# A change to a kernel

A Trainium2 kernel in raw Bass. Each change is traced through the code before it is run; then its result is given, and at the end why.

## The inputs

From the reference program:

~~~python
D_MODEL = 1024
BATCH = 1
SEQ = 256
DEPTH = 2
CHUNK = 64
Q_BLOCK = 128
N_A_LAYERS = DEPTH // 2
N_B_LAYERS = DEPTH - N_A_LAYERS
DIFF_HEAD_DIM = 64
DIFF_V_DIM = 2 * DIFF_HEAD_DIM
DIFF_HEADS = D_MODEL // DIFF_V_DIM
DIFF_WIDTH = DIFF_HEADS * DIFF_V_DIM
MLA_NOPE_DIM = 128
MLA_ROPE_DIM = 64
MLA_V_DIM = 128
MLA_HEADS = D_MODEL // MLA_V_DIM
MLA_Q_RANK = 384
MLA_KV_RANK = 256
ROPE_BASE = 10000.0
N_EXPERTS = 32
N_GROUPS = 8
TOP_K = 2
EXPERT_FF = 256
NORM_EPS = 1e-5
DEEPNORM_ALPHA = (2 * DEPTH) ** 0.25
DEEPNORM_BETA = (8 * DEPTH) ** -0.25
kernel_name = 'hybrid_diffattn_mla_moe_deepnorm'
_drawn_inputs = setup_inputs
def setup_inputs(seed: int = 0) -> dict:
    key = jax.random.key(seed)
    ks = jax.random.split(key, 19)
    d = D_MODEL
    def nrm(k, shape, scale):
        return jax.random.normal(k, shape, dtype=jnp.float32) * scale
    return {
        'x': nrm(ks[0], (BATCH, SEQ, d), 1.0),
        'diff_w_qkv': nrm(ks[1], (N_A_LAYERS, d, 3 * DIFF_WIDTH), d ** -0.5),
        'diff_lambda': nrm(ks[2], (N_A_LAYERS, 4, DIFF_HEAD_DIM), 0.1),
        'diff_subln_g': 1.0 + nrm(ks[3], (N_A_LAYERS, DIFF_V_DIM), 0.01),
        'diff_w_o': nrm(ks[4], (N_A_LAYERS, DIFF_WIDTH, d), DEEPNORM_BETA * DIFF_WIDTH ** -0.5),
        'mla_w_kv_a': nrm(ks[5], (d, MLA_KV_RANK + MLA_ROPE_DIM), d ** -0.5),
        'mla_kv_norm_g': 1.0 + nrm(ks[6], (MLA_KV_RANK,), 0.01),
        'mla_w_kv_b': nrm(ks[7], (MLA_KV_RANK, MLA_HEADS * (MLA_NOPE_DIM + MLA_V_DIM)), MLA_KV_RANK ** -0.5),
        'mla_w_q_a': nrm(ks[8], (N_B_LAYERS, d, MLA_Q_RANK), d ** -0.5),
        'mla_q_norm_g': 1.0 + nrm(ks[9], (N_B_LAYERS, MLA_Q_RANK), 0.01),
        'mla_w_q_b': nrm(ks[10], (N_B_LAYERS, MLA_Q_RANK, MLA_HEADS * (MLA_NOPE_DIM + MLA_ROPE_DIM)), MLA_Q_RANK ** -0.5),
        'mla_w_o': nrm(ks[11], (N_B_LAYERS, MLA_HEADS * MLA_V_DIM, d), DEEPNORM_BETA * (MLA_HEADS * MLA_V_DIM) ** -0.5),
        'router_w': nrm(ks[12], (d, N_EXPERTS), d ** -0.5),
        'router_b': nrm(ks[13], (N_EXPERTS,), 0.01),
        'moe_w_gate': nrm(ks[14], (DEPTH, N_EXPERTS, d, EXPERT_FF), d ** -0.5),
        'moe_w_up': nrm(ks[15], (DEPTH, N_EXPERTS, d, EXPERT_FF), d ** -0.5),
        'moe_w_down': nrm(ks[16], (DEPTH, N_EXPERTS, EXPERT_FF, d), DEEPNORM_BETA * EXPERT_FF ** -0.5),
        'ln_g': 1.0 + nrm(ks[17], (DEPTH, 2, d), 0.01),
        'ln_b': nrm(ks[18], (DEPTH, 2, d), 0.01),
    }
def setup_inputs(seed=0):
    import zlib
    import numpy as np
    out = dict(_drawn_inputs(seed))
    spreads = {}
    factors = {'diff_subln_g': 8.0, 'mla_kv_norm_g': 8.0, 'mla_q_norm_g': 8.0}
    for name, (base, spread) in spreads.items():
        noise = np.random.default_rng([zlib.crc32(name.encode()), seed]).standard_normal(out[name].shape)
        drawn = base * np.exp(spread * noise) if base else spread * noise
        out[name] = jnp.asarray(drawn.astype(out[name].dtype))
    for name, factor in factors.items():
        out[name] = (out[name] * factor).astype(out[name].dtype)
    return out
~~~

## The kernel

This version passes the check below. Parts that the changes do not touch are left out, as marked.

~~~python
import math
from contextlib import ExitStack
import numpy as np
import concourse.bass as bass
from concourse import mybir
F32 = mybir.dt.float32
F32R = mybir.dt.float32r
BF16 = mybir.dt.bfloat16
I32 = mybir.dt.int32
ALU = mybir.AluOpType
ACT = mybir.ActivationFunctionType
AX = mybir.AxisListType
P = 128
SEQ = 256
TT = SEQ // P
D = 1024
KD = D // P
# ... lines 18 to 25 left out
EXPERTS, GROUPS, FF = 32, 8, 256
PER_GROUP = EXPERTS // GROUPS
WIN = 64
PAIRS = EXPERTS // 2
SETS = PAIRS // 2 + 1
SLOTS = 3
KEY = 1024
NSLOT = 2 * SEQ
BLOCKS = NSLOT // WIN
# ... lines 35 to 41 stand in the diff
GATE_PARTS = (2, 5, 8)
LAST_UP_PARTS = (3, 6, 8)
RESIDUAL_PAIRS = (4, 6, 8, 10)
# ... lines 45 to 59 left out
GU = KD * FF
DN = (FF // P) * D
SLOT = 4 * GU + 2 * DN
# ... lines 63 to 69 left out
def swapped(i):
    return i >= 2 and i % 2 == 0
def expert(i, j):
    return 2 * i + (1 - j if swapped(i) else j)
def shape_constants():
# ... lines 75 to 92 left out
    turned = np.array([swapped(i) for i in pairs])
# ... lines 94 to 108 left out
class Phase:
    def __init__(self, sems, totals, layer):
        self.sems, self.totals, self.layer = sems, totals, layer
    def __getitem__(self, name):
        return self.sems[name]
    def __call__(self, name, n):
        return self.sems[name], n + self.layer * self.totals[name]
def build(nc, consts, x, diff_w_qkv, diff_lambda, diff_subln_g, diff_w_o, mla_w_kv_a, mla_kv_norm_g, mla_w_kv_b,
          mla_w_q_a, mla_q_norm_g, mla_w_q_b, mla_w_o, router_w, router_b, moe_w_gate, moe_w_up, moe_w_down,
          ln_g, ln_b, out):
    with ExitStack() as ctx:
# ... lines 120 to 127 left out
        ring, ring_r = zip(*(sb_and_rounded(f"ring{s}", [P, SLOT]) for s in range(SLOTS)))
        xs = sb("x_res", [P, TT, D])
        xT, xT_r = sb_and_rounded("x_T", [P, KD, SEQ])
        work, work_r = sb_and_rounded("work", [P, 8192])
        scratch, scratch_r = sb_and_rounded("scratch", [P, 1920])
# ... lines 133 to 162 left out
        psum = ctx.enter_context(nc.psum_tensor("psum", [P, 8, 512], F32))
# ... lines 164 to 173 left out
        def heads_of(g):
            first = 4 * (g // 6) + 2 * (g % 2)
# ... lines 176 to 220 left out
        sq_junk = work[:, 7808:8192]
        qr_raw = xT[:, 0:4, :].rearrange("p a b -> p (a b)").rearrange("p (t h d) -> p t h d", t=TT, h=HEADS)
        qr_rot = xT[:, 4:8, :].rearrange("p a b -> p (a b)").rearrange("p (t h d) -> p t h d", t=TT, h=HEADS)
        cqT = scratch_r[:, 0:768].rearrange("p (k t) -> p k t", k=QR // P)
        ckvT = scratch_r[:, 768:1280].rearrange("p (k t) -> p k t", k=KVR // P)
# ... lines 226 to 229 left out
        pT = [scratch[:, 768:1152], ring[2][:, 0:384]]
        gb = [a.rearrange("p (s n) -> p s n", s=2) for a in (
# ... lines 232 to 243 stand in the diff
        gate_row = xT[:, 6:8, :]
        diag = scratch[:, 768:1792].rearrange("p (t q n) -> p t q n", t=TT, q=4)
        logit_T = scratch[:, 0:256]
        iota = scratch[:, 256:768]
        comb, comb_b = scratch[:, 0:256], work[:, 7424:7680]
        pick_r, pick_last = work_r[:, 7168:7424], work_r[:, 7424:7680]
        act_s = h_sb = scratch[:, 256:512]
        hT = [scratch[:, a:a + 256].rearrange("p (k c) -> p k c", k=FF // P) for a in (768, 512)]
        window_start = scratch[:, 1792:1792 + EXPERTS]
        g_tmp = scratch[:, 1024:1280]
        y_lo = [work_r[:, 7680:8192], scratch_r[:, 1280:1792]]
        gate_col, gate_col_0, at_col = (small[:, a:a + 1] for a in (16, 17, 18))
        def slot_gu(s, j):
            a = j * 2 * GU
            return ring[s][:, a:a + 2 * GU].rearrange("p (u k f) -> p u k f", u=2, k=KD)
        def slot_pair(s):
            return ring[s][:, 0:4 * GU].rearrange("p (j u k f) -> p j u k f", j=2, u=2, k=KD)
# ... lines 261 to 266 stand in the diff
        x_hi_ready, w_hi_ready, w_lo_ready, w_pool_ready = (
            sem(n) for n in ("x_hi_ready", "w_hi_ready", "w_lo_ready", "w_pool_ready"))
        ld_qkv = [None] + [sem(f"ld_qkv{c}") for c in range(1, 6)]
        ld_qkv0 = [sem(f"ld_qkv0_{q}") for q in range(3)]
        ld_kva, ld_qa, ld_qb, ld_kvb = ld_qkv[1:5]
        ld_gb, x_first, x_second = sem("ld_ln"), sem("x_scaled_first"), sem("x_scaled_second")
        def gb_loaded(l, half=2):
            return ld_gb, 32 * (3 * l + half + 1)
        def scaled(x_sem, l, half=2):
            return x_sem, 3 * l + half + 1
        cast_ready, lam_ready, lam_exp = (sem(n) for n in ("cast_ready", "lam_ready", "lam_exp"))
        totals = {"ps": 4, "sb": KD}
        sems = {n: sem("xt_" + n) for n in totals}
        xt = [Phase(sems, totals, n) for n in range(4)]
# ... lines 281 to 286 left out
        sems = {n: sem(n) for n in totals}
        at = [Phase(sems, totals, l) for l in range(2)]
# ... lines 289 to 294 left out
        sems = {n: sem("ln_" + n) for n in totals}
        ln = [Phase(sems, totals, n) for n in range(4)]
# ... lines 297 to 301 left out
        totals = {"lg_ps": 4, "router_act": 3, "logit": TT + 1, "m_ready": 1, "cnt_sb": 1,
                  "rank_ps": 2, "offs_ready": 1,
                  "pool_prep": 1, "hi_ready": TT, "lo_ps": TT, "lo_ready": TT, "hot_ready": TT, "key_ready": 1, "sort_ps": KD, "sort_act": KD // 2,
                  "sort_dve": KD // 2, "gb_ps": 2, "diag_ready": 4 * TT, "row_ps": TT, "row_sb_a": TT, "row_sb_d": TT,
                  "xg0_ready": 6, "gate_ps": len(GATE_PARTS) + FIRST_JOINT, "xg_ready": 2 * PAIRS - 2, "gu_ps": PAIRS, "s_ready": PAIRS, "h_ready": PAIRS, "ht_ps": PAIRS,
                  "ht_sb": PAIRS, "y0_ps": PAIRS, "y_ps": PAIRS + 1, "y_act": 2 * SETS + 1, "y_dve": 2 * SETS + 1, "g_part": g_parts(PAIRS),
                  "g_ready": SETS, "c_ps": 2 * (SETS - 1), "sum_ps": 2 * TT}
        sems = {n: sem("moe_" + n) for n in totals}
        mo = [Phase(sems, totals, l) for l in range(2)]
        uses = [len(range(s, PAIRS, SLOTS)) for s in range(SLOTS)]
        sems = [{n: sem(f"ring_{n}{s}") for n in ("gate", "up", "dn")} for s in range(SLOTS)]
# ... lines 313 to 319 stand in the diff
        rings = [[Phase(sems[s], {"gate": gate_loads(PAIRS - 1, s), "up": up_loads(PAIRS - 1, s), "dn": 32 * uses[s]}, l)
                  for s in range(SLOTS)] for l in range(2)]
        names = ("w", "xg", "gu", "s", "h", "ht_ps", "ht_sb", "y_ps", "y_act", "y_dve", "g_part", "g", "free")
        ov = [{n: sem(f"ov_{n}{l}") for n in names} for l in range(2)]
        out_done = sem("out_done")
        dve_chain, act_chain, pool_chain = sem("dve_chain"), sem("act_chain"), sem("pool_chain")
        def for_pairs_4_up(eng, body):
            with eng.Fori(0, (PAIRS - 4) // (2 * SLOTS)) as it:
                for j in range(2 * SLOTS):
                    body(it * (2 * SLOTS) + (4 + j), 4 + j)
# ... lines 330 to 336 left out
        def overflows(eng, l):
            eng.wait_ge(*mo[l]("offs_ready", 1))
# ... lines 339 to 364 left out
        def _(sp):
# ... lines 366 to 369 left out
            for ld, rows in zip(ld_qkv0, (slice(0, 2), slice(2, 4), slice(4, KD))):
                sp.dma_start(qkv_chunk(ring, 0)[:, rows, :], wq[:, rows, 0:512]).then_inc(ld, 16)
            for c in range(1, 6):
                cols = slice(QKV_COLS[c] * 512, (QKV_COLS[c] + 1) * 512)
                sp.dma_start(qkv_chunk(ring, c), wq[:, :, cols]).then_inc(ld_qkv[c], 16)
                if c == 2:
                    sp.dma_start(cst[:, P:], consts[:, P:CONSTS]).then_inc(ld_cst, 16)
            def load_wo(w, at_):
                sp.dma_start(ring[2][:, at_:at_ + HEADS * D].rearrange("p (h n) -> p h n", h=HEADS),
                             w[0].rearrange("(h p) n -> p h n", p=P)).then_inc(ld_wo, 16)
            sp.wait_ge(qkv_ps, 4)
            load_wo(diff_w_o, wo_a)
# ... lines 382 to 392 stand in the diff
                load_down(l, i, s)
            def load_ln(l):
                for i, w in enumerate((ln_g, ln_b)):
                    sp.dma_start(gb[l][:, i, :], w[l, 1].partition_broadcast(P)).then_inc(ld_gb, 16)
            def moe(l):
                def reload(i, s):
                    sp.wait_ge(*mo[l]("gu_ps", i - 2))
                    load_gate_up(l, i, s)
                    sp.wait_ge(*mo[l]("y_ps", i - 2))
                    load_down(l, i, s)
                def both_experts(w, i):
                    return w[l, 2 * i:2 * i + 2]
                sp.wait_ge(*mo[l]("offs_ready", 1))
# ... lines 406 to 415 stand in the diff
                    sp.dma_start(slot_pair(s)[:, :, 1, ks, :],
                                 both_experts(moe_w_up, i).rearrange("e (p k) f -> p e k f", k=KD)[:, :, ks, :])\
                      .then_inc(rings[l][s]["up"], 16)
                parts = len(GATE_PARTS)
                sp.wait_ge(*mo[l]("gate_ps", parts + 1))
# ... lines 421 to 436 stand in the diff
                sp.wait_ge(*mo[l]("gu_ps", i - 2))
                load_gate_up(l, i, s, (0,))
                for part, ks in enumerate(slice(a, b) for a, b in zip((0,) + LAST_UP_PARTS, LAST_UP_PARTS)):
                    sp.dma_start(slot_pair(s)[:, :, 1, ks, :],
                                 both_experts(moe_w_up, i).rearrange("e (p k) f -> p e k f", k=KD)[:, :, ks, :])\
                      .then_inc((*last_up, rings[l][s]["up"])[part], 16)
                sp.wait_ge(*mo[l]("y_ps", i - 2))
                for c, cols in enumerate(LAST_DOWN_COLS):
                    for j in range(2):
                        sp.dma_start(slot_dn(s, j)[:, :, cols], moe_w_down[l, expert(i, j)]
                                     .rearrange("(p k) n -> p k n", p=P)[:, :, cols])\
                          .then_inc((*last_down, rings[l][s]["dn"])[c], 16)
            def overflow(l, more):
                with sp.If(more):
                    sp.wait_ge(*mo[l]("y_ps", PAIRS + 1))
# ... lines 452 to 461 left out
                    sp.wait_ge(ov[l]["y_ps"], PAIRS * BLOCKS)
# ... lines 463 to 473 left out
            sp.wait_ge(*mo[0]("gu_ps", 14))
            sp.dma_start(qa, mla_w_q_a[0].rearrange("(p k) n -> p k n", k=KD)).then_inc(ld_qa, 16)
            sp.dma_start(kva, mla_w_kv_a.rearrange("(p k) n -> p k n", k=KD)).then_inc(ld_kva, 16)
            sp.wait_ge(*mo[0]("y_ps", 14))
            load_ln(0)
            sp.dma_start(qb, mla_w_q_b[0].rearrange("(k p) n -> p k n", p=P)).then_inc(ld_qb, 16)
            sp.wait_ge(*mo[0]("y_ps", 15))
# ... lines 481 to 484 left out
            sp.wait_ge(*scaled(x_first, 0))
            sp.wait_ge(*scaled(x_second, 0))
# ... lines 487 to 493 left out
            sp.wait_ge(*mo[1]("xg_ready", 2 * PAIRS - 2))
            load_ln(1)
            for c in range(2):
                cols = slice(c * 512, (c + 1) * 512)
                for t, done in ((0, x_second), (1, x_first)):
                    sp.wait_ge(*scaled(done, 1, 2 + c))
# ... lines 500 to 502 left out
        def _(pe):
            def mm(dst, lhsT, rhs, start, stop):
                return pe.matmul(dst, lhsT, rhs, start=start, stop=stop, skip_group_check=True)
# ... lines 506 to 508 left out
            def row_product(l):
                pe.wait_ge(z_ready, TT * l + 1)
                mm(psum[:, ROW_BANK[l], 0:2 * EXPERTS], ones, routing()["rows"], True, True).then_inc(mo[l]["lg_ps"], 1)
# ... lines 512 to 526 left out
            def diff_attention():
# ... lines 528 to 595 left out
                def values(h):
# ... lines 597 to 602 left out
                    bank = psum[:, o_bank(h), 0:SEQ]
# ... lines 604 to 607 left out
                    mm(bank[:, P:SEQ], a[:, 2 * P:3 * P], v[:, 1, hv], False, True).then_inc(s["o_ps"], 1)
# ... lines 609 to 684 left out
            def mla_attention():
# ... lines 686 to 780 left out
                def scores(first):
                    heads = (first, first + 1)
                    if first >= 4:
                        pe.wait_ge(*s("e_ready", 2 * (first - 2)))
# ... lines 785 to 793 left out
                    for h, bank, r in zip(heads, banks, rows):
                        mm(bank[:, P:3 * P], qr[r, h, P:SEQ], krT2[r, :], False, True).then_inc(s["sc_ps"], 1)
# ... lines 796 to 810 left out
                def values(h):
# ... lines 812 to 814 left out
                    bank = psum[:, 4 + h % 2, :]
                    hv = slice(h * P, (h + 1) * P)
                    mm(bank[:, 0:SEQ], v[:, 0, hv], pT[h % 2][:, 0:SEQ], True, False)
                    mm(bank[:, P:SEQ], v[:, 1, hv], pT[h % 2][:, SEQ:3 * P], False, True).then_inc(s["o_ps"], 1)
# ... lines 819 to 848 left out
            def moe(l):
# ... lines 850 to 857 left out
                def parts(t):
# ... lines 859 to 909 left out
                def sort(t, k):
# ... lines 911 to 913 left out
                    if t == TT - 1:
                        last.then_inc(m["sort_ps"], 1)
# ... lines 916 to 924 left out
                    sort(t, KD - 1)
                def rows(t):
# ... lines 927 to 963 stand in the diff
                    return mm(psum[:, 2 * t + c, :], pick[:, t * P:(t + 1) * P], y_lo[c], False, stop)
                def scale_rows(half):
                    pe.wait_ge(*gb_loaded(l, 1))
                    for r, bank in zip((half, 2 + half), GB_BANKS[half]):
                        last = mm(psum[:, bank, :], ones[32 * r:32 * r + 1, :], gb_rows[r], True, True)
                    last.then_inc(m["gb_ps"], 1)
                def combine(n, c):
                    if n == 0:
                        for t in range(TT):
                            pe.wait_ge(*scaled((x_first, x_second)[t], l, c))
                    pe.wait_ge(*m("g_ready", n + 1))
                    pe.wait_ge(*m("y_act", 2 * n + c + 1))
                    pe.wait_ge(*m("y_dve", 2 * n + c + 1))
                    if n == 0:
                        pe.wait_ge(*m("row_sb_a", TT))
                        pe.wait_ge(*m("row_sb_d", TT))
                    for t in range(TT):
# ... lines 981 to 987 stand in the diff
                    else:
                        pe.wait_ge(*m("xg_ready", i * 2))
                    pe.wait_ge(*rings[l][s]("gate", gate_loads(i, s)))
                    if not first:
                        pe.wait_ge(*m("h_ready", i))
                    def transpose():
                        pe.wait_ge(*m("h_ready", i + 1))
                        if not first:
                            pe.wait_ge(*m("ht_sb", i))
# ... lines 997 to 1011 stand in the diff
                            for part, (a, b) in enumerate(zip((0,) + LAST_UP_PARTS, LAST_UP_PARTS)):
                                if part < len(last_up):
# ... lines 1014 to 1026 stand in the diff
                            rows(1)
                        elif i == PAIRS - 1:
                            combine(SETS - 2, 0)
                            transpose()
# ... lines 1031 to 1042 stand in the diff
                        combine((i - 1) // 2, 1 - i % 2)
                    pe.wait_ge(*m("ht_sb", i + 1))
                    if i < PAIRS - 1:
                        pe.wait_ge(*rings[l][s]("dn", turn * 32))
                        down(i, 0)
                        if i < FIRST_SPLIT or i == PAIRS - 2:
# ... lines 1049 to 1054 stand in the diff
                        for n, cols in enumerate(LAST_DOWN_COLS):
                            if n < len(last_down):
# ... lines 1057 to 1063 stand in the diff
                with pe.If(more_windows):
                    o = ov[l]
                    pe.wait_ge(*m("g_ready", SETS))
                    pe.wait_ge(*m("y_act", 2 * SETS + 1))
                    pe.wait_ge(*m("y_dve", 2 * SETS + 1))
                    pe.sem_inc(o["free"], 1)
# ... lines 1070 to 1077 stand in the diff
                        down_half(0, 0, 0, True, True)
                        down_half(0, 0, 1, True, True).then_inc(o["y_ps"], 1)
                        pe.wait_ge(o["y_act"], n * 2 + 2)
# ... lines 1081 to 1109 left out
        def _(act):
# ... lines 1111 to 1121 left out
            def wo_upper(w, heads):
                for h in heads:
                    act.copy(wo_hi(w, h), wo(ring, w, h)).then_inc(w_hi_ready, 1)
# ... lines 1125 to 1136 left out
            def diff_attention():
                for q in range(4):
                    rows = slice(2 * q, 2 * q + 2)
                    act.wait_ge(*xt[0]("ps", q + 1))
                    act.copy(xT_r[:, rows, :], psum[:, 4 + q, :].rearrange("p (k t) -> p k t", k=2)).then_inc(x_hi_ready, 1)
                    act.wait_ge(ld_qkv0[min(q, 2)], 16)
                    act.copy(w_hi[:, 0, rows, :], qkv_chunk(ring, 0)[:, rows, :]).then_inc(w_hi_ready, 1)
# ... lines 1144 to 1153 left out
                def upper(c, ms):
                    for m in ms:
# ... lines 1156 to 1159 left out
                        act.copy(w_hi[:, c % 2, :, cols], qkv_chunk(ring, c)[:, :, cols]).then_inc(w_hi_ready, 1)
# ... lines 1161 to 1337 left out
            def moe(l):
# ... lines 1339 to 1349 left out
                def upper_part(t):
                    act.wait_ge(*ln[n]("norm", (1, 3)[t]))
                    act.copy(tok_hi[t], xs[:, t, :]).then_inc(m["hi_ready"], 1)
# ... lines 1353 to 1373 left out
                for k in range(0, KD, 2):
                    act.wait_ge(*m("sort_ps", k + 1))
# ... lines 1376 to 1380 left out
                def upper_first(c, ready):
                    act.activation(half(c), psum[:, 4 + c, :], ACT.Copy, scale=gate_col_0).then_inc(ready, 1)
                def upper(n, c, pairs):
                    act.wait_ge(*m(("y0_ps", "y_ps")[c], pairs))
                    act.wait_ge(*m("c_ps", n * 2 + (c - 1)))
                    act.copy(half(c), psum[:, 4 + c, :]).then_inc(m["y_act"], 1)
                def silu(i, first=False):
                    act.wait_ge(*m("gu_ps", i + 1))
                    if not first:
                        act.wait_ge(*m("ht_ps", i))
                    act.activation(act_s, psum[:, 6, 0:FF], ACT.Silu).then_inc(m["s_ready"], 1)
                def transposed(i, b, opening=False):
                    act.wait_ge(*m("ht_ps", i + 1))
                    if not opening:
                        act.wait_ge(*m("y_ps", i - 1))
                    act.copy(hT[b], psum[:, 7, 0:FF].rearrange("p (k c) -> p k c", k=2)).then_inc(m["ht_sb"], 1)
# ... lines 1397 to 1403 left out
                for c in range(2):
                    act.wait_ge(*m(("y0_ps", "y_ps")[c], 1))
# ... lines 1406 to 1423 left out
                act.wait_ge(*m("y0_ps", PAIRS))
                act.wait_ge(*m("c_ps", 2 * (SETS - 1)))
                act.copy(half(0), psum[:, 4, :]).then_inc(m["y_act"], 1)
                for k, cols in enumerate(LAST_DOWN_COLS[1:]):
                    act.wait_ge(*m("y_ps", PAIRS + k))
                    act.copy(y_hi[:, cols], psum[:, LAST_DOWN_BANKS[1 + k], 0:cols.stop - cols.start]).then_inc(m["y_act"], 1)
                with act.If(overflows(act, l)):
                    o = ov[l]
                    def step(i, r, n):
                        act.wait_ge(o["gu"], n + 1)
                        act.activation(act_s, psum[:, 6, 0:FF], ACT.Silu).then_inc(o["s"], 1)
                        act.wait_ge(o["ht_ps"], n + 1)
                        act.copy(hT[0], psum[:, 7, 0:FF].rearrange("p (k c) -> p k c", k=2)).then_inc(o["ht_sb"], 1)
                        act.wait_ge(o["y_ps"], n + 1)
# ... lines 1438 to 1458 left out
        def _(dve):
# ... lines 1460 to 1827 left out
            def moe(l):
# ... lines 1829 to 1914 left out
                def sorted_copy(k):
                    dve.wait_ge(*m("sort_ps", k + 1))
# ... lines 1917 to 1949 left out
                def pick(n):
                    dve.wait_ge(*m("g_part", g_parts(min(2 * n + 1, PAIRS))))
                    dve.tensor_scalar(pick_last if n == SETS - 1 else pick_r, comb, 0.0, None, ALU.is_gt)\
                       .then_inc(m["g_ready"], 1)
                def lower_first(c, ready):
                    dve.scalar_tensor_tensor(out=y_lo[c], in0=psum[:, 4 + c, :], scalar=gate_col_0,
                                             in1=y_hi[:, c * 512:(c + 1) * 512], op0=ALU.mult, op1=ALU.subtract)\
                       .then_inc(ready, 1)
# ... lines 1958 to 1964 left out
                def residual(t, c):
                    cols = slice(c * 512, (c + 1) * 512)
                    dve.wait_ge(*scaled((x_first, x_second)[t], l, c))
                    dve.scalar_tensor_tensor(out=sums[:, t, cols], in0=xs[:, t, cols], scalar=ALPHA,
                                             in1=sums[:, t, cols], op0=ALU.mult, op1=ALU.add)
                def hidden(i):
                    dve.wait_ge(*m("s_ready", i + 1))
                    up = psum[:, 6, FF:2 * FF]
                    if i == 0:
                        dve.tensor_tensor(h_sb, up, act_s, ALU.mult).then_inc(m["h_ready"], 1)
                    else:
                        dve.wait_ge(*m("g_part", g_parts(i + 1)))
                        dve.scalar_tensor_tensor(out=h_sb, in0=up, scalar=gate_col, in1=act_s, op0=ALU.mult,
# ... lines 1978 to 1987 stand in the diff
                    if i > 1:
                        lower(n, 1)
                    weights(i + 1)
                def even_pair(i):
                    n = i // 2
                    hidden(i)
# ... lines 1994 to 2018 left out
                with dve.If(more_windows):
# ... lines 2020 to 2023 left out
                    def step(i, r, n):
                        dve.wait_ge(o["free"], n + 1)
                        dve.wait_ge(o["s"], n + 1)
                        dve.tensor_tensor(h_sb, psum[:, 6, FF:2 * FF], act_s, ALU.mult).then_inc(o["h"], 1)
# ... lines 2028 to 2052 left out
        def _(pool):
            chain = Chain(pool, pool_chain)
            def scale_shift():
# ... lines 2056 to 2059 left out
                pool.tensor_tensor(xs[:, 1, :], xs[:, 1, :], gb[0][:, 1, :], ALU.add).then_inc(x_second, 1)
            def split_wo():
                pool.wait_ge(ld_wo, 32)
                for h in range(4):
# ... lines 2064 to 2077 stand in the diff
                pool.wait_ge(*ln[2 * l]("norm", 1))
                pool.iota(iota, pattern=[[1, NSLOT]], base=0, channel_multiplier=0,
                          allow_small_or_imprecise_dtypes=True).then_inc(m["pool_prep"], 1)
                pool.wait_ge(*m("offs_ready", 1))
                first_starts = [pool.value_load(offs[0:1, j:j + 1], min_val=0, max_val=NSLOT - WIN) for j in range(2)]
                def first_windows(done, ks):
# ... lines 2084 to 2090 stand in the diff
                pool.wait_ge(*m("key_ready", 1))
                pool.wait_ge(*m("sort_ps", KD))
                kg = small[:, 0:8].rearrange("p (q t) -> p q t", q=4)
                for t in range(TT):
                    for q in range(4):
# ... lines 2096 to 2104 stand in the diff
                with pool.If(overflows(pool, l)):
                    pool.wait_ge(*m("gu_ps", PAIRS))
                    def step(i, r, n):
                        pool.wait_ge(ov[l]["free"], n + 1)
                        block_windows(r, ov[l]["xg"])
                    overflow_steps(pool, step)
                    pool.wait_ge(ov[l]["xg"], 2 * PAIRS * BLOCKS)
            def first_tile_out():
                pool.wait_ge(*gb_loaded(1))
                for c in range(2):
                    cols = slice(c * 512, (c + 1) * 512)
                    pool.wait_ge(*ln[3]("sd", TT + c + 1))
                    pool.tensor_tensor(xs[:, 0, cols], xs[:, 0, cols], gb[1][:, 1, cols], ALU.add).then_inc(x_second, 1)
# ... lines 2118 to 2161 left out
            pool.wait_ge(*mo[0]("gu_ps", PAIRS))
# ... lines 2163 to 2178 left out
            pool.wait_ge(*scaled(x_first, 0))
# ... lines 2180 to 2199 left out
~~~

## The check

Each version is built for the chip and then run in the instruction-level simulator with its race detector on. The run must end, and the outputs must be finite and agree with the reference within bounds. A version can fail by a data race, a semaphore race, a deadlock, NaN or inf, wrong values, a read of memory that it has not written, or a refusal by the build. The simulator fills memory that was never written with NaN and refuses most reads of bytes that still belong to an earlier tile.

## Change 1, to the kernel above

~~~diff
--- before.py
+++ after.py
@@ -35,7 +35,7 @@
 BIG = 1e30
 LOADED_TURNS = 4
 FIRST_SPLIT = 5
-FIRST_JOINT = 4
+FIRST_JOINT = 5
 GB_BANKS = ((2, 3), (1, 3))
 LAST_DOWN_COLS = (slice(0, 512), slice(512, 768), slice(768, 1024))
 LAST_DOWN_BANKS = (4, 5, 6)
@@ -232,12 +232,12 @@
             ring[1][:, 10240:SLOT], work[:, 0:2048])]
         XW = NSLOT
         xsT = work[:, 0:KD * XW].rearrange("p (k s) -> p k s", k=KD)
-        xg = work[:, KD * XW:KD * XW + 2 * KD * P].rearrange("p (b k c) -> p b k c", b=2, k=KD)
+        xg = work[:, KD * XW:KD * XW + KD * P].rearrange("p (k c) -> p k c", k=KD)
         top = work[:, KD * XW + 2 * KD * P:KD * XW + 3 * KD * P]
-        gb_rows = [top[32 * r:32 * r + 1, 0:512] for r in range(4)]
+        gb_rows = [work[32 * r:32 * r + 1, 7680:8192] for r in range(4)]
         rw, rw_scaled = (work[:, c:c + KD * EXPERTS].rearrange("p (k e) -> p k e", k=KD) for c in (7680, 7936))
-        tok_hi = [work_r[:, KD * XW:KD * XW + D], xT_r[:, 4:8, :].rearrange("p a b -> p (a b)")]
-        tok_lo = [work_r[:, KD * XW + D:KD * XW + 2 * D], scratch_r[:, 768:1792]]
+        tok_hi = [work_r[:, KD * XW + D:KD * XW + 2 * D], xT_r[:, 4:8, :].rearrange("p a b -> p (a b)")]
+        tok_lo = [work_r[:, KD * XW:KD * XW + D], scratch_r[:, 768:1792]]
         onehot_r = xT_r[:, 0:4, :].rearrange("p a b -> p (a b)").rearrange("p (t s) -> p t s", t=TT)
         y_hi = xT_r[:, 0:4, :].rearrange("p a b -> p (a b)")
         key_row = xT[:, 4:6, :]
@@ -261,6 +261,17 @@
         def slot_dn(s, j):
             a = 4 * GU + j * DN
             return ring[s][:, a:a + DN].rearrange("p (k n) -> p k n", k=FF // P)
+        spare = work[:, KD * XW + D:KD * XW + D + GU]
+        first_gate, first_down = ring[0][:, 0:GU], ring[0][:, 4 * GU:4 * GU + DN]
+        moved_gates = {(3, 0): spare, (4, 0): first_down}
+        def gate_of(i, j):
+            if (i, j) in moved_gates:
+                return moved_gates[i, j].rearrange("p (k f) -> p k f", k=KD)
+            return slot_gu(i % SLOTS, j)[:, 0, :, :]
+        def down_of(i, j):
+            if (i, j) == (3, 0):
+                return first_gate.rearrange("p (k n) -> p k n", k=FF // P)
+            return slot_dn(i % SLOTS, j)
         ld_x, ld_wo, ld_rw = sem("ld_x"), sem("ld_wo"), sem("ld_router")
         SCALES = 6
         ld_ident, ld_cst, ld_scales, ld_small = sem("ld_ident"), sem("ld_cst"), sem("ld_scales"), sem("ld_small")
@@ -313,7 +324,7 @@
         last_down = [sem(f"last_down{n}") for n in range(len(LAST_DOWN_COLS) - 1)]
         last_up = [sem(f"last_up{n}") for n in range(len(LAST_UP_PARTS) - 1)]
         def gate_loads(i, s):
-            parts = len(GATE_PARTS) - 2 if s == 0 and i >= SLOTS else 0
+            parts = len(GATE_PARTS) - 1 if s == 0 and i >= SLOTS else 0
             return 32 * len(range(s, i + 1, SLOTS)) + 16 * parts
         def up_loads(i, s):
             return 32 * len(range(s, i + 1, SLOTS)) - (16 if i == PAIRS - 1 and i % SLOTS == s else 0)
@@ -382,11 +393,12 @@
             def load_gate_up(l, i, s, which=(0, 1), experts=(0, 1)):
                 for u in which:
                     for j in experts:
-                        sp.dma_start(slot_gu(s, j)[:, u, :, :], (moe_w_gate, moe_w_up)[u][l, expert(i, j)]
+                        sp.dma_start(slot_gu(s, j)[:, 1, :, :] if u else gate_of(i, j),
+                                     (moe_w_gate, moe_w_up)[u][l, expert(i, j)]
                                      .rearrange("(p k) f -> p k f", k=KD)).then_inc(rings[l][s][("gate", "up")[u]], 16)
-            def load_down(l, i, s):
-                for j in range(2):
-                    sp.dma_start(slot_dn(s, j), moe_w_down[l, expert(i, j)].rearrange("(p k) n -> p k n", p=P))\
+            def load_down(l, i, s, experts=(0, 1)):
+                for j in experts:
+                    sp.dma_start(down_of(i, j), moe_w_down[l, expert(i, j)].rearrange("(p k) n -> p k n", p=P))\
                       .then_inc(rings[l][s]["dn"], 16)
             def load_pair(l, i, s):
                 load_gate_up(l, i, s)
@@ -406,10 +418,12 @@
                 for r, row in enumerate(gb_rows):
                     w, cols = (ln_g, ln_b)[r // 2], slice(r % 2 * 512, (r % 2 + 1) * 512)
                     sp.dma_start(row, w[l, 0, cols].rearrange("(a n) -> a n", a=1)).then_inc(ld_gb, 16)
+                sp.wait_ge(*mo[l]("sort_ps", KD))
+                load_gate_up(l, 3, 0, (0,), (0,))
                 for part, ks in enumerate(slice(a, b) for a, b in zip((0,) + GATE_PARTS, GATE_PARTS)):
                     sp.wait_ge(*mo[l]("gate_ps", part + 1))
-                    sp.dma_start(slot_pair(0)[:, :, 0, ks, :],
-                                 both_experts(moe_w_gate, 3).rearrange("e (p k) f -> p e k f", k=KD)[:, :, ks, :])\
+                    sp.dma_start(gate_of(3, 1)[:, ks, :],
+                                 moe_w_gate[l, expert(3, 1)].rearrange("(p k) f -> p k f", k=KD)[:, ks, :])\
                       .then_inc(rings[l][0]["gate"], 16)
                 def load_half_up(i, s, half):
                     ks = slice(half * KD // 2, (half + 1) * KD // 2)
@@ -421,16 +435,24 @@
                 load_half_up(3, 0, 0)
                 sp.wait_ge(*mo[l]("gu_ps", 1))
                 load_half_up(3, 0, 1)
+                load_down(l, 3, 0, (0,))
                 sp.wait_ge(*mo[l]("y_ps", 1))
-                load_down(l, 3, 0)
+                load_down(l, 3, 0, (1,))
+                load_gate_up(l, 4, 1, (0,), (0,))
                 for i in range(SLOTS + 1, SLOTS + FIRST_JOINT):
                     s = i % SLOTS
                     sp.wait_ge(*mo[l]("gate_ps", parts + i - SLOTS + 1))
-                    load_gate_up(l, i, s, (0,))
+                    load_gate_up(l, i, s, (0,), (1,) if i in (4, 6) else (0, 1))
                     sp.wait_ge(*mo[l]("gu_ps", i - 2))
                     load_gate_up(l, i, s, (1,))
                     sp.wait_ge(*mo[l]("y_ps", i - 2))
-                    load_down(l, i, s)
+                    if i == 6:
+                        load_gate_up(l, i, s, (0,), (0,))
+                        load_down(l, i, s, (1,))
+                        sp.wait_ge(*mo[l]("gate_ps", parts + 4 + 1))
+                        load_down(l, i, s, (0,))
+                    else:
+                        load_down(l, i, s)
                 for i in range(SLOTS + FIRST_JOINT, PAIRS - 1):
                     reload(i, i % SLOTS)
                 i, s = PAIRS - 1, (PAIRS - 1) % SLOTS
@@ -927,37 +949,38 @@
                     pe.wait_ge(*m("diag_ready", 4 * (t + 1)))
                     mm(psum[:, t, :], ones, diag[:, t, :, :].rearrange("p q n -> p (q n)"), True, True)\
                       .then_inc(m["row_ps"], 1)
-                def gate_or_up(u, s, buf, ks=range(KD)):
+                def gate_or_up(u, i, ks=range(KD)):
                     for k in ks:
                         for j in range(2):
                             last = mm(psum[j * WIN:(j + 1) * WIN, 6, u * FF:(u + 1) * FF],
-                                      xg[:, buf, k, j * WIN:(j + 1) * WIN], slot_gu(s, j)[:, u, k, :],
+                                      xg[:, k, j * WIN:(j + 1) * WIN],
+                                      (slot_gu(i % SLOTS, j)[:, 1, :, :] if u else gate_of(i, j))[:, k, :],
                                       k == 0, k == KD - 1)
                     return last
-                def gate_and_up(s, buf):
+                def gate_and_up(s):
                     for k in range(KD):
                         for j in range(2):
-                            last = mm(psum[j * WIN:(j + 1) * WIN, 6, :], xg[:, buf, k, j * WIN:(j + 1) * WIN],
+                            last = mm(psum[j * WIN:(j + 1) * WIN, 6, :], xg[:, k, j * WIN:(j + 1) * WIN],
                                       slot_gu(s, j)[:, :, k, :], k == 0, k == KD - 1)
                     return last
                 def transpose_h():
                     for k in range(FF // P):
                         last = pe.transpose(psum[:, 7, k * P:(k + 1) * P], h_sb[:, k::FF // P], ident)
                     return last
-                def down_cols(s, b, cols, bank, opens, closes):
+                def down_cols(i, b, cols, bank, opens, closes):
                     for k in range(FF // P):
                         for j in range(2):
                             last = mm(psum[j * WIN:(j + 1) * WIN, bank, 0:cols.stop - cols.start],
-                                      hT[b][:, k, j * WIN:(j + 1) * WIN], slot_dn(s, j)[:, k, cols], opens and k == 0,
+                                      hT[b][:, k, j * WIN:(j + 1) * WIN], down_of(i, j)[:, k, cols], opens and k == 0,
                                       closes and k == FF // P - 1)
                     return last
-                def down_half(s, b, c, opens, closes):
-                    return down_cols(s, b, slice(c * 512, (c + 1) * 512), 4 + c, opens, closes)
+                def down_half(i, b, c, opens, closes):
+                    return down_cols(i, b, slice(c * 512, (c + 1) * 512), 4 + c, opens, closes)
                 def down(i, c):
                     if i % 2 == 1:
                         pe.wait_ge(*m("y_act", i + c))
                         pe.wait_ge(*m("y_dve", i + c))
-                    down_half(i % SLOTS, i % 2, c, i % 2 == 1 or i == 0, i % 2 == 0 or i == PAIRS - 1)\
+                    down_half(i, i % 2, c, i % 2 == 1 or i == 0, i % 2 == 0 or i == PAIRS - 1)\
                         .then_inc(m[("y0_ps", "y_ps")[c]], 1)
                 def add_rows(t, c, pick, start=False, stop=False):
                     mm(psum[:, 2 * t + c, :], pick[:, t * P:(t + 1) * P], y_hi[:, c * 512:(c + 1) * 512], start, False)
@@ -981,7 +1004,7 @@
                         last = add_rows(t, c, pick_r, n == 0)
                     last.then_inc(m["c_ps"], 1)
                 def pair(i, waits_for_up=True):
-                    s, buf, first = i % SLOTS, (i + 1) % 2, i == 0
+                    s, first = i % SLOTS, i == 0
                     turn = i // SLOTS + 1
                     if first:
                         pe.wait_ge(*m("xg0_ready", 2))
@@ -997,15 +1020,15 @@
                         transpose_h().then_inc(m["ht_ps"], 1)
                     if waits_for_up:
                         if first:
-                            gate_or_up(0, s, buf, range(2)).then_inc(m["gate_ps"], 1)
-                            gate_or_up(0, s, buf, range(2, 4))
+                            gate_or_up(0, i, range(2)).then_inc(m["gate_ps"], 1)
+                            gate_or_up(0, i, range(2, 4))
                             pe.wait_ge(*m("xg0_ready", 4))
-                            gate_or_up(0, s, buf, range(4, 5)).then_inc(m["gate_ps"], 1)
-                            gate_or_up(0, s, buf, range(5, 6))
+                            gate_or_up(0, i, range(4, 5)).then_inc(m["gate_ps"], 1)
+                            gate_or_up(0, i, range(5, 6))
                             pe.wait_ge(*m("xg0_ready", 6))
-                            gate_or_up(0, s, buf, range(6, KD)).then_inc(m["gate_ps"], 1)
+                            gate_or_up(0, i, range(6, KD)).then_inc(m["gate_ps"], 1)
                         else:
-                            last = gate_or_up(0, s, buf)
+                            last = gate_or_up(0, i)
                             if i < FIRST_JOINT:
                                 last.then_inc(m["gate_ps"], 1)
                         if i == PAIRS - 1:
@@ -1014,13 +1037,13 @@
                                     pe.wait_ge(last_up[part], 16 * (l + 1))
                                 else:
                                     pe.wait_ge(*rings[l][s]("up", up_loads(i, s)))
-                                last = gate_or_up(1, s, buf, range(a, b))
+                                last = gate_or_up(1, i, range(a, b))
                             last.then_inc(m["gu_ps"], 1)
                         else:
                             pe.wait_ge(*rings[l][s]("up", up_loads(i, s)))
                             if first:
-                                gate_or_up(1, s, buf, range(KD // 2)).then_inc(m["gate_ps"], 1)
-                            gate_or_up(1, s, buf, range(KD // 2 if first else 0, KD)).then_inc(m["gu_ps"], 1)
+                                gate_or_up(1, i, range(KD // 2)).then_inc(m["gate_ps"], 1)
+                            gate_or_up(1, i, range(KD // 2 if first else 0, KD)).then_inc(m["gu_ps"], 1)
                         if first:
                             rows(0)
                             transpose()
@@ -1031,12 +1054,15 @@
                             combine(SETS - 2, 1)
                     else:
                         pe.wait_ge(*rings[l][s]("up", up_loads(i, s)))
-                        gate_and_up(s, buf).then_inc(m["gu_ps"], 1)
-                    if 1 <= i <= FIRST_SPLIT:
+                        gate_and_up(s).then_inc(m["gu_ps"], 1)
+                    if i == 1:
+                        for t in range(TT):
+                            pe.wait_ge(*scaled((x_first, x_second)[t], l, 0))
+                        scale_rows(1)
+                        transpose()
+                    elif 1 < i <= FIRST_SPLIT:
                         combine((i - 1) // 2, 1 - i % 2)
                         transpose()
-                        if i == 1:
-                            scale_rows(1)
                     elif FIRST_SPLIT < i < PAIRS - 1:
                         down(i - 1, 1)
                         transpose()
@@ -1049,6 +1075,8 @@
                             down(i, 1)
                         if first:
                             scale_rows(0)
+                        elif i == 1:
+                            combine(0, 0)
                     else:
                         pe.wait_ge(*m("y_act", i + 1))
                         pe.wait_ge(*m("y_dve", i + 1))
@@ -1057,7 +1085,7 @@
                                 pe.wait_ge(last_down[n], 32 * (l + 1))
                             else:
                                 pe.wait_ge(*rings[l][s]("dn", turn * 32))
-                            down_cols(s, i % 2, cols, LAST_DOWN_BANKS[n], True, True).then_inc(m["y_ps" if n else "y0_ps"], 1)
+                            down_cols(i, i % 2, cols, LAST_DOWN_BANKS[n], True, True).then_inc(m["y_ps" if n else "y0_ps"], 1)
                 more_windows = overflows(pe, l)
                 for i in range(PAIRS):
                     pair(i, i < FIRST_JOINT or i > LOADED_TURNS * SLOTS)
@@ -1070,8 +1098,8 @@
                     def step(i, r, n):
                         pe.wait_ge(o["w"], n * 96 + 96)
                         pe.wait_ge(o["xg"], n * 2 + 2)
-                        gate_or_up(0, 0, 0)
-                        gate_or_up(1, 0, 0).then_inc(o["gu"], 1)
+                        gate_or_up(0, 0)
+                        gate_or_up(1, 0).then_inc(o["gu"], 1)
                         pe.wait_ge(o["h"], n + 1)
                         transpose_h().then_inc(o["ht_ps"], 1)
                         pe.wait_ge(o["ht_sb"], n + 1)
@@ -1978,10 +2006,14 @@
                                                  op1=ALU.mult).then_inc(m["h_ready"], 1)
                 def odd_pair(i):
                     n = i // 2
+                    if i == 1:
+                        hidden(i)
+                        dve.wait_ge(*m("gb_ps", 2))
                     lower(n, 0)
                     if i in (1, PAIRS - 1):
                         lower(n, 1)
-                    hidden(i)
+                    if i > 1:
+                        hidden(i)
                     if i == PAIRS - 1:
                         pick(SETS - 1)
                         return
@@ -2064,14 +2096,14 @@
                     chain(pool.tensor_copy(wo_hi(wo_b, h), wo(ring, wo_b, h)))
                     pool.tensor_tensor(wo(ring_r, wo_b, h), wo(ring, wo_b, h), wo_hi(wo_b, h), ALU.subtract)\
                         .then_inc(w_pool_ready, 1)
-            def windows(i, turned, buf, ready):
+            def windows(i, turned, ready):
                 for j in range(2):
                     a = pool.value_load(offs[0:1, bass.ds(i * 2 + (1 - j if turned else j), 1)], min_val=0,
                                         max_val=NSLOT - WIN)
-                    pool.tensor_copy(xg[:, buf, :, j * WIN:(j + 1) * WIN], xsT[:, :, bass.ds(a, WIN)]).then_inc(ready, 1)
+                    pool.tensor_copy(xg[:, :, j * WIN:(j + 1) * WIN], xsT[:, :, bass.ds(a, WIN)]).then_inc(ready, 1)
             def block_windows(r, ready):
                 for j in range(2):
-                    pool.tensor_copy(xg[:, 0, :, j * WIN:(j + 1) * WIN], xsT[:, :, bass.ds(r * WIN, WIN)])\
+                    pool.tensor_copy(xg[:, :, j * WIN:(j + 1) * WIN], xsT[:, :, bass.ds(r * WIN, WIN)])\
                         .then_inc(ready, 1)
             def moe(l):
                 m = mo[l]
@@ -2084,7 +2116,7 @@
                     pool.wait_ge(*m("sort_act", done))
                     pool.wait_ge(*m("sort_dve", done))
                     for j, a in enumerate(first_starts):
-                        pool.tensor_copy(xg[:, 1, ks, j * WIN:(j + 1) * WIN], xsT[:, ks, bass.ds(a, WIN)])\
+                        pool.tensor_copy(xg[:, ks, j * WIN:(j + 1) * WIN], xsT[:, ks, bass.ds(a, WIN)])\
                             .then_inc(m["xg0_ready"], 1)
                 for done, ks in ((2, slice(0, 4)), (3, slice(4, 6)), (4, slice(6, KD))):
                     first_windows(done, ks)
@@ -2096,9 +2128,10 @@
                         pool.tensor_scalar(diag[:, t, q, :], ident, kg[:, q, t:t + 1], None, ALU.mult)\
                             .then_inc(m["diag_ready"], 1)
                 def pair(i, n):
-                    pool.wait_ge(*m("gu_ps", i - 1))
-                    windows(i, swapped(n), (n + 1) % 2, m["xg_ready"])
-                windows(1, False, 0, m["xg_ready"])
+                    pool.wait_ge(*m("gu_ps", i))
+                    windows(i, swapped(n), m["xg_ready"])
+                pool.wait_ge(*m("gu_ps", 1))
+                windows(1, False, m["xg_ready"])
                 pair(2, 2)
                 pair(3, 3)
                 for_pairs_4_up(pool, pair)
~~~

### Trace

1. Hunks in order.
 - FIRST_JOINT goes from 4 to 5.
 - `xg` becomes one buffer. `gb_rows` moves to work 7680:8192, and `tok_hi[0]`/`tok_lo[0]` swap places.
 - `spare`, `first_gate`, `first_down`, `gate_of` and `down_of` are new.
 - `gate_loads` adds 2 parts instead of 1.
 - SP loads gate through `gate_of`, and down per expert. The loads for pairs 3, 4 and 6 are reordered.
 - PE helpers take a pair index.
 - In pair 1, `scale_rows(1)` moves before the transpose and `combine(0, 0)` goes after the downs.
 - The overflow calls are adapted.
 - DVE `odd_pair(1)` runs `hidden` first, then waits for gb_ps 2.
 - Pool windows use one buffer, with `gu_ps` waits one later.

2. Columns of `work`. KD*XW = 4096, so `xg` is 4096:5120 and `spare` is 5120:7168 (GU = 2048). `pick_r` starts at 7168, so nothing overlaps at that edge. `tok_hi[0]` is 5120:6144 and `top` is 6144:7168, both inside `spare`. The load of gate (3,0) follows `sp.wait_ge(*mo[l]("sort_ps", KD))`, which comes after the last sort matmul on `tok_hi[0]`. Other users of `top` are in omitted lines. The SP wait covers the printed one.

3. First windows. Does pool overwrite `tok_lo[0]` while the sort still reads it? The old first windows went to buffer 1 at 5120:6144, where `tok_lo[0]` stood. The new ones go to 4096:5120, where it stands now. Slice ks 0:4 covers 512 columns and waits for sort_act and sort_dve 2, which follow four sorted banks. The column relation holds for 4:6 and 6:8 too.

4. Single `xg`. Pool writes windows for pair 1 after gu_ps 1, and `pair(i, n)` waits for gu_ps i, meaning pairs 0 to i-1 have read their windows. Pair 2 waits for 2 and pair 15 for 15. PE waits for xg_ready 2*i, so pair 1 waits for 2. The overflow part waits for gu_ps 16. This closes.

5. `gb_rows` share 7680:8192 with `rw`, `rw_scaled` and `y_lo[0]`. The loads follow offs_ready, after routing. `y_lo[0]` is first written in `lower(0, 0)`, now behind `dve.wait_ge(*m("gb_ps", 2))`, after both `scale_rows` calls read the rows. The bytes are ordered.

6. PE pair 1. `scale_rows(1)` writes banks 1 and 3. Bank 3 was read for half 0, and the new waits for `scaled(..., l, 0)` close that. Bank 1 held `rows(1)`. The row_sb_a and row_sb_d waits used to be met first inside `combine(0, 0)`, which now comes later. Whether the scaling on DVE follows both row copies is in omitted lines, so this stays unsettled. The same lines decide whether `scaled` half 0 precedes `odd_pair(1)`. If it did not, PE would wait for it while DVE waited for gb_ps 2.

7. Counts on gate_ps. Pair 0 gives 3 parts plus 1 for half of up, making 4. Pairs 1 to 4 give 5 to 8, and the total is 3 + 5 = 8. The loop runs i = 4..7 with waits 5, 6, 7, 8, each meaning pair i-3 has read its gates. Gate loads on slot 0 at pair 3 are 32 for pair 0, 16 for (3,0) and 48 for the three parts, making 96. `gate_loads(3, 0)` = 64 + 32 = 96. They agree.

8. Moved weights.
 - Down (3,0) goes to ring 0 [0:2048] after gu_ps 1, when gate (0,0) has been read.
 - Gate (4,0) goes to `first_down` after y_ps 1.
 - For i = 6, gate (6,0) follows y_ps 4, when down (3,0) has been read. Down (6,0) follows gate_ps 8, when gate (4,0) has been read.
 - Pair 5 uses `gate_and_up` on slot 2, and pair 6 finds its gate back in the slot.
 - Overflow uses pair 0's places.

 The bytes are in order everywhere here.

9. Semaphores of the early loads. Down (3,0) increments `rings[l][0]["dn"]` by 16, and SP issues it after `sp.wait_ge(*mo[l]("gu_ps", 1))`. When does PE wait for pair 0's own downs? It does so in `pair(0)`, after `pe.wait_ge(*m("ht_sb", i + 1))`, with `pe.wait_ge(*rings[l][s]("dn", turn * 32))`, that is 32. The gu_ps 1 increment comes before rows(0), the transpose and that wait. So the third increment of 16 can arrive before PE passes its wait for 32.

10. Can it stand in for one of the two it counts? Pair 0's downs give 16 each. If one has landed and down (3,0) lands, the count is 32 and `down(0, 0)` starts with an expert's weights possibly missing. Both come from the SP queue. The Trainium skill's DMA page says completion is not FIFO per issuing engine, and that DMAs in flight sharing one semaphore can fill each other's count. The printed SP code has no wait for pair 0's downs before the new load. Before the change, `load_down(l, 3, 0)` came wholly after y_ps 1, which follows PE's wait.

11. The same question for gate (4,0). It is issued after y_ps 1 and adds 16 to `rings[l][1]["gate"]`. PE waits for 32 there at the start of `pair(1)`, after the y_ps 1 increment at the end of pair 0. Pair 1's two gate loads and this one can meet that wait in different combinations. The old loads waited for gate_ps 5, behind PE's wait.

12. Gate (3,0) is issued after sort_ps 8 and adds to `rings[l][0]["gate"]`. PE reaches its wait for 32 in `pair(0)`, following the sort and xg0_ready. Again no printed wait puts PE's check before the extra increment. The old parts each waited for gate_ps, which PE increments after its wait.

13. Could the data be in by then anyway? Pair 0's weights may have been loaded long before, so values could come out right in a run. That is timing, not ordering. The code elsewhere gives `last_up` and `last_down` their own semaphores for parts awaited separately, and these three loads have none.

14. Weighing. The moved bytes, counts and windows close. The bank 1 reuse and the scaling order on DVE depend on omitted lines. Three places let a later load's increment reach a semaphore before an earlier, smaller wait on it is passed. These hold on the printed lines, and the first is gate (3,0) in layer 0. A semaphore race is forecast. The remaining doubt is an omitted wait that confirms the first loads.

Verdict before the run: it fails with a semaphore race (chance of passing: 24 in 100).

### Result

The version failed with a semaphore race.

~~~text
SemaphoreRace: SP (I-100) increments semaphore 213:ring_gate0 from 32 to 48 and is not ordered after PE (I-1467)'s wait for it >= 32, which can be met by SP (I-74) (incremented it to 16), SP (I-75) (incremented it to 32) and also by SP (I-75) (incremented it to 32) and this update: on hardware the wait may pass after either.
~~~

## Trying a fix

Steps 9 to 12 found it. The message is step 12's case in layer 0: gate (3,0) raises `ring_gate0` from 32 to 48, unordered with PE I-1467's wait for 32, which counts I-74 and I-75. Steps 9 and 11's loads slip alike. SP must await the counted increments before each early load.

~~~diff
--- before.py
+++ after.py
@@ -420,4 +420,5 @@
                     sp.dma_start(row, w[l, 0, cols].rearrange("(a n) -> a n", a=1)).then_inc(ld_gb, 16)
                 sp.wait_ge(*mo[l]("sort_ps", KD))
+                sp.wait_ge(*rings[l][0]("gate", gate_loads(0, 0)))
                 load_gate_up(l, 3, 0, (0,), (0,))
                 for part, ks in enumerate(slice(a, b) for a, b in zip((0,) + GATE_PARTS, GATE_PARTS)):
@@ -436,7 +437,9 @@
                 sp.wait_ge(*mo[l]("gu_ps", 1))
                 load_half_up(3, 0, 1)
+                sp.wait_ge(*rings[l][0]("dn", 32))
                 load_down(l, 3, 0, (0,))
                 sp.wait_ge(*mo[l]("y_ps", 1))
                 load_down(l, 3, 0, (1,))
+                sp.wait_ge(*rings[l][1]("gate", gate_loads(1, 1)))
                 load_gate_up(l, 4, 1, (0,), (0,))
                 for i in range(SLOTS + 1, SLOTS + FIRST_JOINT):
~~~

Each early increment now follows both increments that PE's wait for 32 counts, so it cannot stand in for either; ordering after PE's wait itself is not needed. Totals stay as they are. The new waits ask only for loads that PE needed before SP's next progress in the old order, so a deadlock is unlikely. The remaining risk is step 6's unsettled reuse of bank 1 and the DVE order, which the first fault may have hidden. Chance of passing: 77 in 100.

The patched version passed the check.

The pass confirms the cure: all three early loads now start after the two increments that PE's smaller wait counts. The three waits were tested only together, and the patched version was not run on a chip. It gives up the overlap of these loads with those they follow, and holds SP's later loads too. "SP must await" is too strong: separate semaphores, as `last_up` has, are another way. No other printed place needs mending.

## Why change 1 failed

The rule is that an increment which a wait does not count, if it can stand in for one that the wait counts, must be ordered after that wait, or after the increments that the wait counts. The check holds a wait for at least a count to this rule. Before the change the first condition held: `gate_ps` and `y_ps` 1, raised by PE after its waits, stood before these loads. On a chip, the Trainium skill's DMA page says, DMAs in flight sharing a semaphore can satisfy a wait before the earlier data has landed, so PE could multiply with unlanded weights.

The trace in hindsight. The forecast was right: step 12 names the reported load and wait, and step 14 ranks it first. Steps 9 and 11 name two further places of the same kind, on `rings[l][0]["dn"]` and `rings[l][1]["gate"]`; these rest on the printed lines alone, since neither run reported them, and the patched version orders both loads. Steps 5 and 6 rested on left-out lines: the body of `lower`, and the DVE scaling order against the row copies. The patch leaves that PE and DVE code unchanged and passed, so the doubts of step 6 about a simulated race or deadlock close.

To carry over. When a prefetch is moved earlier and keeps a shared DMA semaphore, check that its increment is ordered after every smaller wait on that semaphore, or after the increments which that wait counts, even when its destination bytes are free and the final count agrees.
